# Two-layer trunk: gated recurrence, rotary attention, Fourier mixing, split-precision MLP

A Trainium2 kernel in Tile, and a series of changes to it. Each change is traced through the code, then its result is given.

Each layer is traced by generators that `weave` interleaves on a modelled tensor-engine clock `self.clk`: two `hgrn_levels` streams, a `side` stream for attention, and `main` for the projections, the Fourier mixer, the output projection and the MLP. Weights arrive one chunk ahead through `prefetch` and are held as high and low parts, and `mac3` accumulates their products in PSUM. The scalar and vector engines evacuate PSUM into SBUF; tiles of one tag share the slots that `BUFS` gives it in SBUF or `PBUFS` in PSUM. Named events in `self.evt` order the emission of the streams, while Tile derives semaphores and slot releases from the accesses. Each mixer leaves `gm` tiles in `self.mix`, which `out_proj` reads.

## The inputs

The reference program's inputs, by name, type and shape:

~~~text
x: float32 [1, 512, 1024]
positions: int32 [1, 512]
attn_norm_w: float32 [2, 1024]
w_in: float32 [2, 1024, 3072]
hgrn_lower_bounds: float32 [2, 2, 256]
w_out: float32 [2, 1024, 1024]
mlp_norm_w: float32 [2, 1024]
w_up: float32 [2, 1024, 4096]
w_down: float32 [2, 4096, 1024]
final_norm_w: float32 [1024]
~~~

## The kernel

This version passes the check below. Parts that the changes do not touch are left out, as marked.

~~~python
import math
from contextlib import ExitStack
import numpy as np
import concourse.bacc as bacc
import concourse.bass as bass
import concourse.tile as tile
from concourse import mybir
from concourse.bass_utils import run_bass_kernel_spmd
F32 = mybir.dt.float32
FR = mybir.dt.float32r
I32 = mybir.dt.int32
U8 = mybir.dt.uint8
AF = mybir.ActivationFunctionType
OP = mybir.AluOpType
PSUM = bass.MemoryType.PSUM
DRAM = bass.MemoryType.DRAM
D = 1024
S = 512
DEPTH = 2
DFF = 4096
P = 128
KT = D // P
EPS = 1e-6
NEG = -1e30
MAGIC = 12582912.0
NLEV = 5
COLD = 258
LN = (3.0, 3.5, 8.0)
LH = (5.0, 2.5, 2.0, 3.0, 1.0, 2.5)
LA = (5.0, 3.0, 0.8, 1.6)
LM = 2.0
HP = 400
DEEP = 2
START = "dqk{}1"
QUANT = 4
MANUAL = {mybir.EngineType.PE}
BUFS = {"gh": 9, "gm": 8, "ga": 10, "kl": 2, "th": 3, "tq": 3, "ta": 3, "rs": 6, "fss": 4, "ast": 3, "hw": 2,
        "wraw": 3, "wh": 2, "wl": 2, "xh": 1, "xl": 1, "rb": 1, "rr": 1, "pre": 2}
PBUFS = {"mm": 3, "sc": 2, "tr": 2, "pv": 1}
def _split12(a):
    a = np.asarray(a, np.float64)
    m, e = np.frexp(a)
    h = np.ldexp(np.rint(m * 4096.0), e - 12)
    l = (a - h).astype(np.float32).astype(np.float64)
    m, e = np.frexp(l)
    l = np.ldexp(np.rint(m * 4096.0), e - 12)
    return h.astype(np.float32), l.astype(np.float32)
def _constants():
    c = {}
    cf = np.zeros((P, 132), np.float32)
    cf[:, :128] = np.eye(P)
    cf[:, 128] = 1.0 / D
    cf[:64, 129] = 1.0 / 64
    cf[64:, 130] = 1.0 / 64
    inv = (10000.0 ** (-np.arange(0, 64, 2) / 64)).astype(np.float32)
    cf[:, 131] = np.tile(inv, 4)
    c["c_misc"] = cf
    u = np.arange(896)[None, :] - 384
    p = np.arange(P)[:, None]
# ... lines 60 to 63 left out
    c["c_lnc"] = lnc
    sel = np.zeros((P, 4, P), np.float32)
    for ch in range(4):
        for f in range(32):
            sel[32 * ch + f, ch, f::32] = 1.0
    c["c_sel"] = sel
    m = np.zeros((P, NLEV, 32), np.float32)
    s = (np.arange(P) % 32)[:, None]
# ... lines 72 to 89 left out
    c["c_d2"] = np.ascontiguousarray(np.stack([h[0], l[0], h[1], l[1]]).reshape(4, P, 4 * COLD))
    return c
def _inv2pi_parts():
    num = 159154943091895335768883763372514362034459645740456448747667344058896797634226535
    den = 10 ** len(str(num))
    out, tot = [], 0
    for sh in (14, 12, 12, 12, 12):
        num <<= sh
        q = num // den
        num -= q * den
        tot += sh
        out.append(float(q) * 2.0 ** (-tot))
    return out
class Trunk:
    def __init__(self, ctx, tc, t):
        self.tc, self.nc, self.t = tc, tc.nc, t
        pool = lambda name, bufs, **kw: ctx.enter_context(tc.tile_pool(name=name, bufs=bufs, **kw))
        self.cp = pool("cp", 1)
        self.ps = pool("ps", 1, space=PSUM)
        self.dr = pool("dr", 2, space=DRAM)
        self.clk = 0.0
        self.evt = {}
        self.wlist = self.weight_order()
        self.wnext = []
        self.fresh = []
        if True:
            self.run()
    def mm(self, out, a, b, **kw):
        n = 1
        for d in out.shape[1:]:
            n *= d
        rate = 2400.0 if b.dtype == FR else 600.0 * 128.0 / max(32, out.shape[0])
        self.clk += max(n / rate, 0.026)
        self.nc.tensor.matmul(out, a, b, **kw)
    def tp(self, out, a, ident):
        self.clk += 0.107
        self.nc.tensor.transpose(out, a, ident)
    def weave(self, streams):
        live = [[g, 0.0] for g in streams]
        while live:
            while self.fresh:
                live.insert(0, [self.fresh.pop(), 0.0])
            times = [self.evt.get(w, 1e9) if isinstance(w, str) else w for _, w in live]
            i = next((i for i, w in enumerate(times) if w <= self.clk), None)
            if i is None:
                i = min(range(len(live)), key=lambda j: times[j])
                assert times[i] < 1e9, [w for _, w in live]
                self.clk = times[i]
            try:
                live[i][1] = next(live[i][0])
            except StopIteration:
                live.pop(i)
    def psum(self, tag, name):
        return self.ps.tile([P, 512], F32, tag=tag, name=name, bufs=PBUFS[tag])
    def buf(self, tag, shape, name, dt=F32):
        return self.cp.tile(shape, dt, tag=tag, name=name, bufs=BUFS[tag])
    def xk(self, k):
        return self.x[k // 2][:, k % 2, :]
    def setup(self):
        nc, cp, t = self.nc, self.cp, self.t
        self.one = cp.tile([P, 1], F32, name="one")
        nc.vector.memset(self.one, 1.0)
        self.preload(AF.Exp, self.one)
        self.nw = cp.tile([P, 2, DEPTH, KT], F32, name="nw")
        nc.sync.dma_start(self.nw, t["nw"])
        lbp = cp.tile([P, DEPTH, 4], F32, name="lbp")
        nc.sync.dma_start(lbp, t["lb"])
        self.lower_bounds(lbp)
        self.new_x("in")
        for k in range(KT):
            nc.sync.dma_start(self.xk(k), t["x"][:, k, :])
            if k == 0:
                self.prefetch()
        self.misc = cp.tile([P, 132], F32, name="misc")
        nc.sync.dma_start(self.misc, t["c_misc"])
        self.ident = self.misc[:, 0:128]
    def preload(self, func, src):
        nc = self.nc
        self.nc.scalar.activation(self.buf("pre", [P, 1], f"pre{len(self.wlist)}_{func.name}"), src, func)
    def setup_mixers(self):
        nc, cp, t = self.nc, self.cp, self.t
        self.lnc = cp.tile([P, 896], F32, name="lnc")
        self.mask = cp.tile([P, NLEV, 32], U8, name="mask")
        pos_i = self.buf("tq", [P, P], "pos_i", I32)
        for c in range(4):
            nc.sync.dma_start(pos_i[32 * c:32 * c + 32], t["pos"][c:c + 1, :].to_broadcast([32, P]))
        mf = self.buf("tq", [P, NLEV, 32], "mask_f")
        nc.sync.dma_start(mf, t["c_mask"])
        sel = self.buf("ga", [P, 4, P], "sel")
        nc.sync.dma_start(sel, t["c_sel"])
        nc.sync.dma_start(self.lnc, t["c_lnc"])
        nc.vector.tensor_copy(self.mask, mf)
        self.rope_args = (pos_i, sel)
    def new_x(self, name):
        self.x = [self.buf("gh", [P, 2, S], f"x_{name}{i}") for i in range(KT // 2)]
    def lower_bounds(self, lbp):
        nc, cp = self.nc, self.cp
        m = cp.tile([P, 4], F32, name="lbm")
        e = cp.tile([P, DEPTH, 4], F32, name="lbe")
        r = cp.tile([P, 4], F32, name="lbr")
        self.lb = cp.tile([P, DEPTH, 4], F32, name="lbv")
        self.oml = cp.tile([P, DEPTH, 4], F32, name="oml")
        nc.vector.tensor_tensor(m, lbp[:, 0], lbp[:, 1], op=OP.max)
        nc.vector.tensor_tensor(e, lbp, m[:, None, :].to_broadcast([P, DEPTH, 4]), op=OP.subtract)
        nc.scalar.activation(e, e, AF.Exp)
        nc.vector.tensor_tensor(r, e[:, 0], e[:, 1], op=OP.add)
        nc.vector.reciprocal(r, r)
        nc.vector.tensor_tensor(e, e, r[:, None, :].to_broadcast([P, DEPTH, 4]), op=OP.mult)
        nc.vector.tensor_tensor(self.lb[:, 0], e[:, 0], e[:, 0], op=OP.subtract)
        nc.vector.tensor_tensor(self.lb[:, 1], e[:, 0], e[:, 1], op=OP.add)
        nc.vector.tensor_tensor(self.lb[:, 1], self.lb[:, 1], e[:, 0], op=OP.subtract)
        nc.vector.tensor_scalar(self.oml, self.lb, -1.0, 1.0, op0=OP.mult, op1=OP.add)
    def rope_tables(self, pos_i, sel):
        nc, cp = self.nc, self.cp
        v = nc.vector
        tl = self.buf("ga", [P, 8, P], "rope_t")
        ang, acc, prod, rnd, a2 = (tl[:, i, :] for i in range(5))
        trig = tl[:, 5:7, :]
        a1 = self.buf("ga", [P, P], "rope_a1", FR)
        v.tensor_copy(ang, pos_i)
        v.tensor_scalar(ang, ang, self.misc[:, 131:132], None, op0=OP.mult)
        v.tensor_copy(a1, ang)
        a1 = a1.bitcast(F32)
        v.tensor_tensor(a2, ang, a1, op=OP.subtract)
        c = _inv2pi_parts()
        v.tensor_scalar(acc, a1, c[4], None, op0=OP.mult)
        for a, k in ((a2, 3), (a1, 3), (a2, 2)):
            v.scalar_tensor_tensor(acc, a, c[k], acc, op0=OP.mult, op1=OP.add)
        for a, k in ((a1, 2), (a2, 1), (a1, 1), (a2, 0), (a1, 0)):
            v.tensor_scalar(prod, a, c[k], None, op0=OP.mult)
            v.tensor_scalar(rnd, prod, MAGIC, MAGIC, op0=OP.add, op1=OP.subtract)
            v.tensor_tensor(prod, prod, rnd, op=OP.subtract)
            v.tensor_tensor(acc, acc, prod, op=OP.add)
        rope = self.buf("ga", [P, 2, S], "rope")
        self.rope = self.dr.tile([P, 2, S], F32, tag="drope", name="drope", bufs=1)
        for i, off in enumerate((0.25, 0.0)):
            if off:
                v.tensor_scalar(prod, acc, off, None, op0=OP.add)
            else:
                v.tensor_copy(prod, acc)
            for _ in range(2):
                v.tensor_scalar(rnd, prod, MAGIC, MAGIC, op0=OP.add, op1=OP.subtract)
                v.tensor_tensor(prod, prod, rnd, op=OP.subtract)
            tr = trig[:, i, :]
            nc.scalar.activation(tr, prod, AF.Sin, scale=2.0 * math.pi)
            ps = self.psum("tr", f"rope_ps{i}")
            for ch in range(4):
                self.mm(ps[:, ch * P:(ch + 1) * P], sel[:, ch, :], tr, start=True, stop=True)
            nc.scalar.activation(rope[:, i, :], ps, AF.Copy)
        nc.scalar.dma_start(self.rope, rope)
    def weight_order(self):
        w, o = self.t, []
        for l in range(DEPTH):
            for i in (4, 0, 1, 5, 2, 3, 6, 7, 8, 9, 10, 11, 12, 13, 18, 19, 14, 15, 16, 17, 20, 21, 22, 23):
                o.append((w["w_in"][l, i], f"in{l}_{i}"))
            for i in range(2):
                o.append((i, f"fc{l}_{i}"))
            for m in range(KT):
                o.append((w["w_out"][l, m], f"wo{l}_{m}"))
            for hf in range(2):
                for f in range(16):
                    o.append((w["w_up"][l, 16 * hf + f], f"up{l}_{16 * hf + f}"))
                if l < DEPTH - 1:
                    for m in range(KT):
                        for c in range(2):
                            o.append((w["w_dn"][hf, m, c], f"dn{l}_{hf}{m}{c}"))
                else:
                    for q in range(4):
                        for c in range(4):
                            o.append((w["w_dt"][hf, q, c], f"dt{l}_{hf}{q}{c}"))
        return o
    def prefetch(self):
        nc = self.nc
        if not self.wlist:
            return
        src, name = self.wlist.pop(0)
        h = self.buf("wh", [P, 1032], f"wh_{name}", FR)
        l = self.buf("wl", [P, 1032], f"wl_{name}", FR)
        if isinstance(src, int):
            nc.gpsimd.dma_start(h, self.t["c_d2"][2 * src])
# ... lines 270 to 275 left out
        self.wnext.append((name, h, l))
    def weights(self, name, ahead=True):
        if not self.wnext:
            self.prefetch()
        n, h, l = self.wnext.pop(0)
        assert n == name, (n, name)
        if ahead and not self.wnext:
            self.prefetch()
        return h, l
    def mac3(self, out, triples, start, stop, by_tile=False):
# ... lines 286 to 293 left out
        for i, (a, b) in enumerate(seq):
            self.mm(out, a, b, start=start and i == 0, stop=stop and i == len(seq) - 1, skip_group_check=True)
            if i % QUANT == QUANT - 1:
                yield 0.0
# ... lines 298 to 311 left out
    def norm_operands(self, which, layer):
        nc = self.nc
        xh = self.buf("xh", [P, KT, S], f"xh{which}{layer}", FR)
        xl = self.buf("xl", [P, KT, S], f"xl{which}{layer}", FR)
        acc = self.buf("th", [P, S], f"nacc{which}{layer}")
        for k in range(KT):
# ... lines 318 to 332 left out
    def norm_stats(self, which, layer):
# ... lines 334 to 337 left out
        for it in range(4):
            self.mm(ps[:, it:it + 1], acc[:, it * P:(it + 1) * P], self.misc[:, 128:129], start=True, stop=True)
        with self.tc.high_priority():
            rcol = self.rsqrt_small(ps[:, 0:4], 4, f"n{which}{layer}")
            if which == 0:
# ... lines 343 to 345 left out
        for it in range(4):
            self.mm(ps2[:, it * P:(it + 1) * P], rcol[:, it:it + 1].to_broadcast([P, P]), self.ident,
                    start=True, stop=True)
        rb = self.buf("rb", [P, S], f"rb{which}{layer}")
        nc.scalar.activation(rb, ps2, AF.Copy)
        self.rcol, self.rb = rcol, rb
        self.evt[f"rb{which}{layer}"] = self.clk
    def proj_T(self, name, by_tile=False, tag="mm"):
        h, l = self.weights(name)
        ps = self.psum(tag, f"mm_{name}")
        yield from self.mac3(ps, [(h[:, k * P:(k + 1) * P], l[:, k * P:(k + 1) * P], self.xh[:, k, :], self.xl[:, k, :])
                                  for k in range(KT)], True, True, by_tile)
        return ps
    def proj_tok(self, names, name, xh, xl, evac, tags=("mm", "mm")):
# ... lines 360 to 371 left out
    def hgrn_proj(self, layer, p):
        nc = self.nc
        v = nc.vector
        tags = (("mm", "mm", "mm"), ("sc", "sc", "pv"))[p]
        zq = yield from self.proj_T(f"in{layer}_{4 + p}", p == 0, tags[0])
        zz = []
        self.fresh.append(self.hgrn_gates(layer, p, zq, zz))
        for j in range(2):
            zz.append((yield from self.proj_T(f"in{layer}_{2 * p + j}", False, tags[1 + j])))
        self.evt[f"zp{layer}{p}"] = self.clk
    def hgrn_gates(self, layer, p, zq, zz):
# ... lines 383 to 385 left out
        yield f"zp{layer}{p}"
        with self.tc.high_priority(offset=HP):
            qn = self.buf("th", [P, S], f"hqn{layer}{p}")
            v.tensor_tensor(qn, zq, self.rb, op=OP.mult)
# ... lines 390 to 415 left out
    def hgrn_pad(self, lv, k):
        for lo in (0, 64):
            half = lambda z: z[lo:lo + 64].rearrange("p j s -> p (j s)").rearrange("p (n e b) -> p n e b", e=2, b=1 << lv)[:, :, lo // 64, :]
            self.nc.scalar.activation(half(self.kp[lv]), half(k), AF.Copy)
    def hgrn_values(self, layer):
        nc = self.nc
        self.hv = self.buf("gm", [P, 4, 256], f"hv{layer}")
        self.gs = self.buf("gm", [P, 2, S], f"gs{layer}")
        def ev(it, ps):
            nc.scalar.activation(self.hv[:, it, :], ps, AF.Copy, scale=self.rcol[:, it:it + 1])
        yield from self.proj_tok([f"in{layer}_6", f"in{layer}_7"], f"hi{layer}",
                                 lambda k: self.xh[:, k, :], lambda k: self.xl[:, k, :], ev)
        self.evt[f"hv{layer}"] = self.clk + 1.0
    def hgrn_gate(self, layer, p):
        nc = self.nc
        v = nc.vector
        zg = yield from self.proj_T(f"in{layer}_{8 + p}")
        gn = self.buf("th", [P, S], f"hgn{layer}{p}")
        v.tensor_tensor(gn, zg, self.rb, op=OP.mult)
        sg = self.buf("th", [P, S], f"hgs{layer}{p}")
        nc.scalar.activation(sg, gn, AF.Sigmoid)
        v.tensor_tensor(self.gs[:, p, :], gn, sg, op=OP.mult)
        self.evt[f"hg{layer}{p}"] = self.clk + 1.0
    def hgrn_levels(self, layer, p):
# ... lines 440 to 448 left out
        def groups(ps, kk, qq):
            for j in range(2):
                for it in range(4):
                    for g in range(4):
                        c0 = it * P + g * 32
                        cc = j * 128 + it * 32
                        mm(ps[32 * g:32 * g + 32, cc:cc + 32], kk[:, j, c0:c0 + 32], qq[:, j, c0:c0 + 32],
                           start=True, stop=True, skip_group_check=True)
        ps = self.psum(tag, f"hd{layer}{p}")
        groups(ps, k, qq)
# ... lines 459 to 463 left out
        for lv in range(7):
# ... lines 465 to 467 left out
            elif blk == 32:
                hb = [self.psum(tag, f"hb{layer}{p}{j}") for j in range(2)]
                for j in range(2):
                    for it in range(4):
                        for w in range(2):
                            c0 = it * P + 64 * w
                            cs = slice(c0, c0 + 64)
                            mm(hb[j][64 * w:64 * w + 32, cs], k[0:64, j, c0:c0 + 32], q[0:64, j, cs], start=True, stop=True, skip_group_check=True)
                            mm(hb[j][64 * w + 32:64 * w + 64, cs], k[64:128, j, c0 + 32:c0 + 64], q[64:128, j, cs], start=True, stop=True, skip_group_check=True)
            else:
                for j in range(2):
                    for it in range(4):
                        c0, c1, c2 = it * P, it * P + 64, it * P + 128
                        mm(hb[j][0:64, c1:c2], k[0:64, j, c0:c1], q[0:64, j, c1:c2], start=True, stop=True, skip_group_check=True)
                        mm(hb[j][64:128, c0:c1], k[64:128, j, c1:c2], q[64:128, j, c0:c1], start=True, stop=True, skip_group_check=True)
                for j in range(2):
                    nc.scalar.activation(at[:, j].rearrange("p a b -> p (a b)"), hb[j], AF.Copy)
            nb = S // blk
            te = tot.rearrange("p (n e) -> p n e", e=2)
            if lv > 0:
# ... lines 488 to 491 left out
                te = tot.rearrange("p (n e) -> p n e", e=2)
            with self.tc.high_priority(offset=HP):
                for z, odd, lo in ((k, 0, 0), (k, 1, 64), (q, 1, 0), (q, 0, 64)):
                    zv = z[lo:lo + 64].rearrange("p j s -> p (j s)").rearrange("p (n e b) -> p n e b", e=2, b=blk)
# ... lines 496 to 517 left out
            ps = self.psum(tag, f"hk{layer}{p}{j}")
            for a in range(4):
                self.tp(ps[:, a * P:(a + 1) * P], k[:, j, a * P:(a + 1) * P], self.ident)
            nc.scalar.activation(kt[:, j].rearrange("p a b -> p (a b)"), ps, AF.Copy)
        yield self.clk + LH[2]
        yield f"hv{layer}"
        ps = self.psum(("tr", "sc")[p], f"hs{layer}{p}")
        pss = ps.rearrange("p (j a c) -> p j a c", j=2, a=4)
        for j in range(2):
            h = 2 * p + j
            for a in range(3):
                for dr in range(2):
                    lo = 64 * dr
                    mm(pss[lo:lo + 64, j, a + dr, :], kt[:, j, a + dr, lo:lo + 64], self.hv[:, a + dr, 64 * h:64 * h + 64],
                       start=True, stop=True, skip_group_check=True)
        v.tensor_copy(st[0:64, :, 1, :], pss[0:64, :, 0, :])
        v.tensor_copy(st[64:128, :, 2, :], pss[64:128, :, 3, :])
        for j in range(2):
            for a in (1, 2):
                v.scalar_tensor_tensor(st[0:64, j, a + 1, :], st[0:64, j, a, :], new[0:64, j, a:a + 1], pss[0:64, j, a, :],
                                       op0=OP.mult, op1=OP.add)
                b = 3 - a
                v.scalar_tensor_tensor(st[64:128, j, b - 1, :], st[64:128, j, b, :], new[64:128, j, b:b + 1], pss[64:128, j, b, :],
                                       op0=OP.mult, op1=OP.add)
        yield self.clk + LH[3]
        po = self.psum("pv", f"ho{layer}{p}")
        for it in range(4):
            ss = slice(it * P, (it + 1) * P)
            for j in range(2):
                h = 2 * p + j
                mm(po[64 * j:64 * j + 64, ss], self.hv[:, it, 64 * h:64 * h + 64], at[:, j, it, :],
                   start=it == 0, stop=False, skip_group_check=True)
            for j in range(2):
                mm(po[64 * j:64 * j + 64, ss], st[:, j, it, :], q[:, j, ss], start=False, stop=it == 3, skip_group_check=True)
        sq = self.buf("ta", [P, S], f"hsq{layer}{p}")
        nc.scalar.activation(sq, po, AF.Square)
        yield self.clk + LH[4]
        pn = self.psum(("tr", "sc")[p], f"hn{layer}{p}")
        for it in range(4):
            mm(pn[:, 2 * it:2 * it + 2], sq[:, it * P:(it + 1) * P], self.misc[:, 129:131], start=True, stop=True)
        r = self.rsqrt_small(pn[:, 0:8], 8, f"h{layer}{p}")
        yield self.clk + LH[5]
        yield f"hg{layer}{p}"
        pb = self.psum(("tr", "sc")[p], f"hbc{layer}{p}")
        for it in range(4):
            for j in range(2):
                mm(pb[64 * j:64 * j + 64, it * P:(it + 1) * P], r[:, 2 * it + j:2 * it + j + 1].to_broadcast([P, 64]), self.ident,
                   start=True, stop=True, skip_group_check=True)
        rg = self.buf("ta", [P, S], f"hrg{layer}{p}")
        v.tensor_tensor(rg, self.gs[:, p, :], pb, op=OP.mult)
        og = self.buf("ta", [P, S], f"hog{layer}{p}")
        v.tensor_tensor(og, rg, po, op=OP.mult)
        self.mix_in(layer, p, og)
        self.evt[f"ho{layer}{p}"] = self.clk
    def mix_in(self, layer, k, val):
        m = self.buf("gm", [P, 2, S], f"mix{layer}{k}", FR)
        self.nc.scalar.activation(m[:, 0, :], val, AF.Copy)
        self.nc.vector.tensor_tensor(m[:, 1, :], val, m[:, 0, :].bitcast(F32), op=OP.subtract)
        self.mix[k] = m
        self.evt[f"mix{layer}{k}"] = self.clk + LM
    def rope_scale(self, layer):
        nc = self.nc
        self.rr = self.buf("rr", [P, 2, S], f"rr{layer}")
        nc.scalar.dma_start(self.rr, self.rope)
        for i in range(2):
            nc.gpsimd.tensor_tensor(self.rr[:, i, :], self.rr[:, i, :], self.rb, op=OP.mult)
    def attn_qk(self, layer, g, which):
        nc = self.nc
        v = nc.vector
        base = 10 + 4 * g + 2 * which
        p1 = yield from self.proj_T(f"in{layer}_{base}")
        p2 = yield from self.proj_T(f"in{layer}_{base + 1}")
        cos, sin = self.rr[:, 0, :], self.rr[:, 1, :]
        sc = 0.125 if which == 0 else 1.0
        hh = self.buf("ga", [P, 2, S], f"qkh{which}{layer}{g}", FR)
        ll = self.buf("ga", [P, 2, S], f"qkl{which}{layer}{g}", FR)
        dd = self.dr.tile([4, 192, S], F32, tag=f"d{which}", name=f"d{which}{layer}{g}")
        dl = self.dr.tile([4, 64, S], F32, tag="dl", name=f"dl{layer}{g}") if which else None
        for i, (a, b, op) in enumerate(((p1, p2, OP.subtract), (p2, p1, OP.add))):
            ta = self.buf("tq", [P, S], f"ra{which}{layer}{g}{i}")
            tb = self.buf("tq", [P, S], f"rb{which}{layer}{g}{i}")
            v.tensor_tensor(ta, a, cos, op=OP.mult)
            v.tensor_tensor(tb, b, sin, op=OP.mult)
            v.tensor_tensor(ta, ta, tb, op=op)
            nc.scalar.activation(hh[:, i, :], ta, AF.Copy, scale=sc)
            v.scalar_tensor_tensor(ll[:, i, :], ta, sc, hh[:, i, :].bitcast(F32), op0=OP.mult, op1=OP.subtract)
        hs, ls = (b.bitcast(F32).rearrange("p i t -> p (i t)") for b in (hh, ll))
        row = lambda d, a: d[:, a:a + 64, :].rearrange("h (r i) t -> h r (i t)", i=2)
        for a, b in (((64, hs), (128, ls), (0, ls)) if which == 0 else ((0, hs), (64, hs))):
            nc.sync.dma_start(row(dd, a), b)
        if which:
            nc.sync.dma_start(row(dl, 0), ls)
        return dd, dl
    def attn_proj(self, layer, g):
        nc = self.nc
        dq = yield from self.attn_qk(layer, g, 0)
        dk = yield from self.attn_qk(layer, g, 1)
        self.dqk[g] = (dq[0], dk[0], dk[1])
        self.evt[f"dqk{layer}{g}"] = self.clk + 4.0
        va = self.buf("ga", [P, 4, 256], f"va{layer}{g}")
        def ev(it, ps):
            nc.scalar.activation(va[:, it, :], ps, AF.Copy, scale=self.rcol[:, it:it + 1])
        yield from self.proj_tok([f"in{layer}_{18 + 2 * g}", f"in{layer}_{19 + 2 * g}"], f"cv{layer}{g}",
                                 lambda k: self.xh[:, k, :], lambda k: self.xl[:, k, :], ev)
        self.va[g] = va
        self.evt[f"va{layer}{g}"] = self.clk + 1.0
    def attn_load(self, layer, g, pr):
        nc = self.nc
        if pr:
            yield f"qk{layer}{g}0"
        yield f"dqk{layer}{g}"
        hs = slice(2 * pr, 2 * pr + 2)
        qs = self.buf("ga", [P, 2, S], f"qs{layer}{g}{pr}", FR)
        ks = self.buf("ga", [P, 2, S], f"ks{layer}{g}{pr}", FR)
        kl = self.buf("kl", [P, S], f"kl{layer}{g}{pr}", FR)
        dq, dk, dl = self.dqk[g]
        dq2 = dq[hs].rearrange("a r t -> (a r) t")
        nc.gpsimd.dma_start(qs, bass.AP(tensor=dq2.tensor, offset=dq2.offset + 64 * S, ap=[[S, P], [P * S, 2], [1, S]]))
        nc.gpsimd.dma_start(ks, dk[hs, 0:P, :].rearrange("a r t -> r a t"))
        nc.gpsimd.dma_start(kl, dl[hs].rearrange("a r t -> (a r) t"))
        self.qk[g, pr] = (qs, ks, kl)
        self.evt[f"qk{layer}{g}{pr}"] = max(self.clk, self.evt[f"dqk{layer}{g}"]) + LA[0]
    def attn_heads(self, layer):
        nc = self.nc
        v, mm = nc.vector, self.mm
# ... lines 643 to 645 left out
        def score(i):
# ... lines 647 to 651 left out
            sc = self.psum("sc", f"sc{nm}")
            mm(sc, qs[:, j, ss], ks[:, j, :], start=True, stop=False)
            mm(sc, qs[lo, j, ss], kl[lo], start=False, stop=True)
            tt = self.buf("ta", [P, S], f"at{nm}")
            st4 = self.buf("ast", [P, 4], f"ast{nm}")
# ... lines 657 to 663 left out
        def turn(i):
            g, pr, it, j = tiles[i]
            if j == 0:
                pts[i // 2] = self.buf("ga", [P, 2, 4, P], f"pt{layer}{g}{pr}{it}")
            pt, tt = pts[i // 2], sc_t.pop(i)
            tr = self.psum("tr", f"at_tr{layer}{g}{pr}{j}{it}")
            for jt in range(4):
                self.tp(tr[:, jt * P:(jt + 1) * P], tt[:, jt * P:(jt + 1) * P], self.ident)
            nc.scalar.activation(pt[:, j], tr.rearrange("p (a b) -> p a b", b=P), AF.Copy)
            ready["t", i] = self.clk + LA[2]
        def value(i):
# ... lines 675 to 679 left out
            for jt in range(4):
                for j in range(2):
                    hh = 2 * pr + j
                    mm(o[64 * j:64 * j + 64, ss], va[:, jt, 64 * hh:64 * hh + 64], pt[:, j, jt, :],
                       start=it == 0 and jt == 0, stop=jt == 3, skip_group_check=True)
            if it == 3:
                self.mix_in(layer, 4 + 2 * g + pr, o)
# ... lines 687 to 689 left out
        while vi < n // 2:
# ... lines 691 to 698 left out
            if si < n and si - ti < DEEP and (si // 2 - vi) < 3:
                g, pr, it, j = tiles[si]
                w = 0.0
                if it == 0 and j == 0:
                    w = max(self.evt.get(f"{e}", never) for e in (f"qk{layer}{g}{pr}", f"va{layer}{g}", START.format(layer)))
                if w < never:
                    pick.append((w, 0))
            if not pick:
                yield f"qk{layer}{g}{pr}"
                yield f"va{layer}{g}"
                yield START.format(layer)
                continue
            now = [c for w, c in pick if w <= self.clk]
# ... lines 712 to 730 left out
    def fourier(self, layer):
        nc, t = self.nc, self.t
        v = nc.vector
        us = []
        d1 = self.buf("tq", [P, 2, 256], f"d1{layer}", FR)
        nc.gpsimd.dma_start(d1, t["c_d1"].rearrange("h p a b -> p h (a b)"))
        for p in range(2):
            pu = yield from self.proj_T(f"in{layer}_{22 + p}")
            u = self.buf("gh", [P, 2, S], f"fu{layer}{p}", FR)
            nc.scalar.activation(u[:, 0, :], pu, AF.Copy)
            v.tensor_tensor(u[:, 1, :], pu, u[:, 0, :].bitcast(F32), op=OP.subtract)
# ... lines 742 to 744 left out
        for it in range(4):
            ps = self.psum("mm", f"f1{layer}{it}")
            ss = slice(it * P, (it + 1) * P)
            for p in range(2):
                yield from self.mac3(ps[:, p * 256:(p + 1) * 256], [(us[p][:, 0, ss], us[p][:, 1, ss], d1[:, 0, :], d1[:, 1, :])], p == 0, True)
            tm = self.buf("th", [P, S], f"ft{layer}{it}")
            nc.scalar.activation(tm, ps, AF.Copy, scale=self.rcol[:, it:it + 1])
            a = self.buf("gh", [P, 2, 2, 256], f"fab{layer}{it}", FR)
            nc.scalar.activation(a[:, 0].rearrange("p a b -> p (a b)"), tm, AF.Copy)
            v.tensor_tensor(a[:, 1].rearrange("p a b -> p (a b)"), tm, a[:, 0].rearrange("p a b -> p (a b)").bitcast(F32), op=OP.subtract)
# ... lines 755 to 758 left out
        for i in range(2):
            ch, cl = self.weights(f"fc{layer}_{i}")
            for p in range(2):
                ps = self.psum("mm", f"f2{layer}{p}{i}")
                yield from self.mac3(ps[:, 0:COLD], [(ab[it][:, 0, p, i * P:(i + 1) * P], ab[it][:, 1, p, i * P:(i + 1) * P],
                                                     ch[:, it * COLD:(it + 1) * COLD], cl[:, it * COLD:(it + 1) * COLD]) for it in range(4)], True, True)
                pq[p][i] = ps
                if i == 1:
                    qq = self.buf("th", [P, S], f"fq{layer}{p}")
                    nc.scalar.activation(qq[:, 0:257], pq[p][1][:, 0:257], AF.Copy)
                    yy = self.buf("th", [P, S], f"fy{layer}{p}")
                    v.tensor_tensor(yy[:, 0:257], pq[p][0][:, 0:257], qq[:, 0:257], op=OP.subtract)
                    v.tensor_tensor(yy[:, 511:256:-1], pq[p][0][:, 1:256], qq[:, 1:256], op=OP.add)
                    self.mix_in(layer, 2 + p, yy)
                    yield self.clk + (1.5 if p == 0 else 0.0)
    def side(self, layer):
        yield f"ho{layer}0"
        yield f"ho{layer}1"
        self.fresh.append(self.attn_load(layer, 0, 0))
        self.fresh.append(self.attn_load(layer, 0, 1))
        yield from self.attn_heads(layer)
    def main(self, layer):
        nc = self.nc
        self.mix = [None] * 8
        self.dqk, self.qk, self.va = {}, {}, {}
        self.kp = [self.buf("ga", [P, 2, S], f"kp{layer}{lv}") for lv in range(NLEV)]
        for lv in range(NLEV):
            nc.gpsimd.memset(self.kp[lv], 0.0)
        self.norm_operands(0, layer)
        self.fresh.append(self.norm_stats(0, layer))
        if layer == 0:
            self.setup_mixers()
        yield from self.hgrn_proj(layer, 0)
        yield from self.hgrn_proj(layer, 1)
        yield from self.hgrn_values(layer)
        yield from self.hgrn_gate(layer, 0)
        yield from self.hgrn_gate(layer, 1)
        if layer == 0:
            with self.tc.issue_after(self.late.ins):
                self.rope_tables(*self.rope_args)
        self.rope_scale(layer)
        yield from self.attn_proj(layer, 0)
        yield from self.attn_proj(layer, 1)
        yield from self.fourier(layer)
        yield from self.out_proj(layer)
        yield from self.mlp(layer)
    def out_mac(self, ps, h, l, ks):
        return self.mac3(ps, [(h[:, k * P:(k + 1) * P], l[:, k * P:(k + 1) * P], self.mix[k][:, 0, :], self.mix[k][:, 1, :])
                              for k in ks], 0 in ks, KT - 1 in ks)
    def out_proj(self, layer):
        nc = self.nc
        src = self.t["x"] if layer == 0 else self.spill
        self.new_x(f"a{layer}")
        part = []
        for m in range(KT):
            if m == 0:
                for i in range(2):
                    h, l = self.weights(f"wo{layer}_{i}", i == 0)
                    ps = self.psum("mm", f"mo{layer}{i}")
                    yield from self.out_mac(ps, h, l, (0, 1, 2, 3, 4, 5))
                    part.append((h, l, ps))
                for k in (6, 7):
                    yield f"mix{layer}{k}"
# ... lines 822 to 834 left out
    def mlp_act(self, layer, f, ps):
        nc = self.nc
        r = self.buf("ta", [P, S], f"mr{layer}{f}")
        nc.vector.scalar_tensor_tensor(r, ps, 0.0, self.rb, op0=OP.max, op1=OP.mult)
        a = self.buf("ga" if f % 16 < 10 else "gm", [P, 2, S], f"ma{layer}{f}", FR)
        nc.scalar.activation(r, r, AF.Square)
        nc.scalar.activation(a[:, 0, :], r, AF.Copy)
        nc.vector.tensor_tensor(a[:, 1, :], r, a[:, 0, :].bitcast(F32), op=OP.subtract)
        return a
    def mlp(self, layer):
# ... lines 845 to 851 left out
        for half in range(2):
# ... lines 853 to 860 left out
            if last:
                if half == 0:
                    yield "xtok"
                if half == 1:
                    fw = self.buf("gm", [P, D], "fw")
                    nc.sync.dma_start(fw, self.t["fw"].to_broadcast([P, D]))
                    xo = [self.buf("gm", [P, D], f"fo{it}") for it in range(4)]
                    ss = [self.buf("fss", [P, 8], f"fss{it}") for it in range(4)]
                for q in range(4):
                    def ev(it, ps, q=q):
                        cs = slice(q * 256, (q + 1) * 256)
                        d = self.xt[it][:, cs]
                        nc.vector.tensor_tensor(d, d, ps, op=OP.add)
                        if half == 1:
                            st = ss[it]
                            o = xo[it][:, cs]
                            nc.scalar.activation(o, d, AF.Square, accum_out=st[:, q:q + 1])
                            if q == 3:
                                r = self.final_scale(it, st)
                            nc.vector.tensor_tensor(o, d, fw[:, cs], op=OP.mult)
                            if 0 < q < 3:
                                nc.vector.tensor_tensor(st[:, q:q + 1], st[:, q:q + 1], st[:, q - 1:q], op=OP.add)
                            if q == 3:
                                nc.scalar.activation(xo[it][:, 0:512], xo[it][:, 0:512], AF.Copy, scale=r)
                                nc.sync.dma_start(self.t["out"][it * P:(it + 1) * P, 0:512], xo[it][:, 0:512])
                                nc.vector.tensor_scalar(xo[it][:, 512:], xo[it][:, 512:], r, None, op0=OP.mult)
                                nc.sync.dma_start(self.t["out"][it * P:(it + 1) * P, 512:], xo[it][:, 512:])
# ... lines 888 to 898 left out
    def x_tok(self):
        nc = self.nc
        yield self.clk + 20.0
        for it in range(4):
            for hf in range(2):
                ps = self.psum("tr", f"xt{it}{hf}")
                for k in range(4):
                    self.tp(ps[:, k * P:(k + 1) * P], self.xk(4 * hf + k)[:, it * P:(it + 1) * P], self.ident)
                nc.vector.tensor_copy(self.xt[it][:, hf * 512:(hf + 1) * 512], ps)
                yield self.clk + 4.0
        self.evt["xtok"] = self.clk
    def final_scale(self, it, st):
        v = self.nc.vector
        m, s, y, e = (st[:, i:i + 1] for i in (4, 5, 6, 7))
        v.tensor_tensor(s, st[:, 2:3], st[:, 3:4], op=OP.add)
        v.tensor_scalar(m, s, 1.0 / D, EPS, op0=OP.mult, op1=OP.add)
        self.nc.scalar.activation(s, m, AF.Sqrt)
        v.reciprocal(y, s)
        v.tensor_tensor(e, y, y, op=OP.mult)
        v.tensor_tensor(e, e, m, op=OP.mult)
        v.tensor_scalar(e, e, -0.5, 1.5, op0=OP.mult, op1=OP.add)
        v.tensor_tensor(y, y, e, op=OP.mult)
        return y
    def run(self):
        self.setup()
        for layer in range(DEPTH):
            self.weave([self.hgrn_levels(layer, 0), self.hgrn_levels(layer, 1), self.side(layer), self.main(layer)])
            if layer + 1 < DEPTH:
                self.spill = self.dr.tile([P, KT, S], F32, tag="spill", name=f"spill{layer}", bufs=1)
                for k in range(KT // 2):
                    self.nc.gpsimd.dma_start(self.spill[:, 2 * k:2 * k + 2, :], self.x[k])
# ... lines 930 to 939 left out
    def chunk_T(w, cols):
        k = w.shape[0] // P
        return w[:, cols].reshape(k, P, len(cols)).transpose(1, 0, 2).reshape(P, -1)
    def chunk_tok(w, cols, k0):
        return chunk_T(w[k0 * P:(k0 + 4) * P], cols)
# ... lines 945 to 962 left out
                    cols = np.concatenate([b + 64 * (4 * g + h) + 32 * hf + r(32) for h in range(4)])
                    ch.append(chunk_T(w, cols))
        for g in range(2):
            for c in range(2):
                ch.append(chunk_tok(w, cv + 256 * g + r(256), 4 * c))
        for p in range(2):
            ch.append(chunk_T(w, bu + P * p + r(P)))
        for i, c in enumerate(ch):
            out[l, i] = c
    a["w_in"] = out
    w_out = np.asarray(w_out)
    a["w_out"] = cc(w_out.reshape(DEPTH, KT, P, KT, P).transpose(0, 3, 2, 1, 4).reshape(DEPTH, KT, P, 1024))
    w_up = np.asarray(w_up)
    a["w_up"] = cc(w_up.reshape(DEPTH, KT, P, 32, P).transpose(0, 3, 2, 1, 4).reshape(DEPTH, 32, P, 1024))
    w_down = np.asarray(w_down)
    a["w_dn"] = cc(w_down[0].reshape(2, 2, 8, P, KT, P).transpose(0, 4, 1, 3, 2, 5).reshape(2, KT, 2, P, 1024))
    a["w_dt"] = cc(w_down[1].reshape(2, 4, 4, P, 4, 256).transpose(0, 4, 1, 3, 2, 5).reshape(2, 4, 4, P, 1024))
    a.update(_constants())
    return a
def build(arrays):
    nc = bacc.Bacc("TRN2", target_bir_lowering=False, num_devices=1)
    t = {}
    for name, a in arrays.items():
        t[name] = nc.dram_tensor(f"in_{name}", a.shape, mybir.dt.from_np(a.dtype), kind="ExternalInput").ap()
    t["out"] = nc.dram_tensor("out_0", (S, D), F32, kind="ExternalOutput").ap()
    with tile.TileContext(nc, schedule_with_timeline_sim=True) as tc:
        with ExitStack() as ctx:
            Trunk(ctx, tc, t)
    return nc
def kernel(**inputs):
    arrays = _layout(**inputs)
    nc = build(arrays)
    r = run_bass_kernel_spmd(nc, [{f"in_{k}": v for k, v in arrays.items()}], core_ids=[0])
    return np.asarray(r.results[0]["out_0"]).reshape(1, S, D)
~~~

## The check

Each version is built for the chip and then run in the instruction-level simulator with its race detector on. The run must end, and the outputs must be finite and agree with the reference within bounds. A version can fail by a data race (a PSUM bank conflict among them), a semaphore race, a deadlock, NaN or inf, wrong values, a read of memory that it has not written, or a refusal by the build. The simulator fills memory that was never written with NaN and refuses most reads of bytes that still belong to an earlier tile. Tile gives a tile its slot at its first write; tiles of one tag take their slots in the order in which the code first writes them, while other ready work may be reordered; a deadlock over slots is found when the kernel is built.

## Change 1, to the kernel above

This one passes the check and is taken as given; a later change starts from it.

~~~diff
--- before.py
+++ after.py
@@ -112,7 +112,7 @@
         self.wlist = self.weight_order()
         self.wnext = []
         self.fresh = []
-        if True:
+        with tc.manual_schedule(engines=MANUAL):
             self.run()
     def mm(self, out, a, b, **kw):
         n = 1
@@ -985,7 +985,7 @@
     for name, a in arrays.items():
         t[name] = nc.dram_tensor(f"in_{name}", a.shape, mybir.dt.from_np(a.dtype), kind="ExternalInput").ap()
     t["out"] = nc.dram_tensor("out_0", (S, D), F32, kind="ExternalOutput").ap()
-    with tile.TileContext(nc, schedule_with_timeline_sim=True) as tc:
+    with tile.TileContext(nc) as tc:
         with ExitStack() as ctx:
             Trunk(ctx, tc, t)
     return nc
~~~

## Change 2, to the kernel above

~~~diff
--- before.py
+++ after.py
@@ -175,7 +175,7 @@
             nc.sync.dma_start(pos_i[32 * c:32 * c + 32], t["pos"][c:c + 1, :].to_broadcast([32, P]))
         mf = self.buf("tq", [P, NLEV, 32], "mask_f")
         nc.sync.dma_start(mf, t["c_mask"])
-        sel = self.buf("ga", [P, 4, P], "sel")
+        sel = self.buf("gm", [P, 4, P], "sel")
         nc.sync.dma_start(sel, t["c_sel"])
         nc.sync.dma_start(self.lnc, t["c_lnc"])
         nc.vector.tensor_copy(self.mask, mf)
~~~

The change allocates the rope selection tile `sel` under the tag `gm` instead of `ga`. Two things are to be checked: whether `sel`, `hv`, `gs` and the `mix` tiles can pass through the eight `gm` slots with no release depending on a tile queued behind it, and whether the `ga` tiles, with `sel` gone from their sequence, still each get a slot that earlier work frees.

`sel` is filled by DMA in `setup_mixers`, so it is the first `gm` tile; `hv` and `gs` follow, then eight `mix` tiles, eleven for eight slots. The first eight need no release, so only the last three `mix` tiles wait. Only four `mix` tiles come from outside attention, so by the sixth at least two attention tiles have been written. `side` starts attention after `ho{layer}0` and `ho{layer}1`, and `START` asks for `dqk{}1`, which `main` sets after rope.

The last readers of `hv` (the second `po`), `gs` (the second `rg`) and `sel` (the `rope_ps` matmuls) are therefore all traced earlier, and none reads a waiting `mix` tile. Three releases meet three waiters. `sel` takes 2 KiB of a 4 KiB slot, so the tag does not grow.

In `ga` the printed sequence is now five `kp`, `rope_t`, `rope_a1` and `rope`, eight of ten slots. The first `qkh` and `qkl` fill the ten. The next pair follows the last readers of `rope_t`, `rope_a1` and `rope`, the last being `nc.scalar.dma_start(self.rope, rope)`. Later `ga` tiles keep the order that they have in the sound kernel, with one tile fewer ahead of them, so no waiter gains a dependency.

Verdict: it passes the check.

Result: the version passed the check.

## Change 3, to the kernel above

~~~diff
--- before.py
+++ after.py
@@ -202,10 +202,10 @@
     def rope_tables(self, pos_i, sel):
         nc, cp = self.nc, self.cp
         v = nc.vector
-        tl = self.buf("ga", [P, 8, P], "rope_t")
+        tl = self.buf("gm", [P, 8, P], "rope_t")
         ang, acc, prod, rnd, a2 = (tl[:, i, :] for i in range(5))
         trig = tl[:, 5:7, :]
-        a1 = self.buf("ga", [P, P], "rope_a1", FR)
+        a1 = self.buf("gm", [P, P], "rope_a1", FR)
         v.tensor_copy(ang, pos_i)
         v.tensor_scalar(ang, ang, self.misc[:, 131:132], None, op0=OP.mult)
         v.tensor_copy(a1, ang)
~~~

The change allocates the rope scratch tiles `rope_t` and `rope_a1` under the tag `gm` instead of `ga`, leaving `sel` and `rope` in `ga`. Two things are to be checked: whether `rope_t` and `rope_a1` get `gm` slots among `hv`, `gs` and the `mix` tiles without a circular wait, and whether `rope` and the `ga` tiles after it still get slots that earlier work frees.

`hv`, `gs`, `rope_t`, `rope_a1` and eight `mix` tiles make twelve `gm` tiles in layer 0, for eight slots. The rope pair is written in `main` straight after the gates, before the attention and Fourier projections, with at most `hv`, `gs` and the two recurrence `mix` tiles ahead, so it needs no release. Its first write, `v.tensor_copy(ang, pos_i)`, needs the four DMAs into `pos_i` and the already traced `self.late`, and reads no `mix` tile; by first-write order it also follows any `mix` tile written ahead of it, which needs no release either.

The last four `mix` tiles wait. Four `mix` tiles come from outside attention, so the fifth is or follows an attention tile, hence both `ho` events and `dqk{}1`. By then the last readers of `hv`, `gs`, `rope_t` and `rope_a1` are all traced: four releases for four waiters, with no circle. `rope_t` is 8 × 128 × 4 = 4096 bytes, the size of a `[P, 2, S]` slot.

`ga` now holds five `kp`, `sel` and `rope`, seven of ten, so `rope` waits for no release. The first `qkh`, `qkl` and the second `qkh` fill the ten. After them, `sel` is freed by `rope_ps`, `rope` by its DMA store, and each `qkh`/`qkl` pair by `nc.sync.dma_start`, all traced before the next waiter.

Verdict: it passes the check.

Result: the version passed the check.

## Change 4, on top of change 1

~~~diff
--- before.py
+++ after.py
@@ -31,7 +31,7 @@
 LM = 2.0
 HP = 400
 DEEP = 2
-START = "dqk{}1"
+START = "ho{}1"
 QUANT = 4
 MANUAL = {mybir.EngineType.PE}
 BUFS = {"gh": 9, "gm": 8, "ga": 10, "kl": 2, "th": 3, "tq": 3, "ta": 3, "rs": 6, "fss": 4, "ast": 3, "hw": 2,
@@ -240,7 +240,7 @@
     def weight_order(self):
         w, o = self.t, []
         for l in range(DEPTH):
-            for i in (4, 0, 1, 5, 2, 3, 6, 7, 8, 9, 10, 11, 12, 13, 18, 19, 14, 15, 16, 17, 20, 21, 22, 23):
+            for i in (4, 0, 1, 5, 2, 3, 6, 7, 18, 19, 20, 21, 8, 9, 10, 11, 12, 13, 14, 15, 16, 17, 22, 23):
                 o.append((w["w_in"][l, i], f"in{l}_{i}"))
             for i in range(2):
                 o.append((i, f"fc{l}_{i}"))
@@ -609,11 +609,12 @@
             nc.sync.dma_start(row(dl, 0), ls)
         return dd, dl
     def attn_proj(self, layer, g):
-        nc = self.nc
         dq = yield from self.attn_qk(layer, g, 0)
         dk = yield from self.attn_qk(layer, g, 1)
         self.dqk[g] = (dq[0], dk[0], dk[1])
         self.evt[f"dqk{layer}{g}"] = self.clk + 4.0
+    def attn_values(self, layer, g):
+        nc = self.nc
         va = self.buf("ga", [P, 4, 256], f"va{layer}{g}")
         def ev(it, ps):
             nc.scalar.activation(va[:, it, :], ps, AF.Copy, scale=self.rcol[:, it:it + 1])
@@ -791,6 +792,8 @@
         yield from self.hgrn_proj(layer, 0)
         yield from self.hgrn_proj(layer, 1)
         yield from self.hgrn_values(layer)
+        yield from self.attn_values(layer, 0)
+        yield from self.attn_values(layer, 1)
         yield from self.hgrn_gate(layer, 0)
         yield from self.hgrn_gate(layer, 1)
         if layer == 0:
~~~

The change moves the attention value projections, with their weights, to just before `hgrn_gate`, and sets `START` to `ho{}1`. Two things are to be checked: whether the first `po` can release the `pv` slot without gate or `pb` matmuls emitted after the second `po`, and whether `va`, `rope_t`, `rope_a1` and `rope` get `ga` slots without waiting on tensor-engine work ordered behind them.

`PBUFS` gives `pv` one slot. The first `po` is last read by `v.tensor_tensor(og, rg, po, op=OP.mult)`; `rg` reads `self.gs`, which `hgrn_gate(layer, 0)` makes from chunk 8. After `zp{layer}1`, `main` now emits chunks 6, 7, 18, 19, 20 and 21 before chunk 8: 31 of clock, at three products per term, where 10 stood. The second `hgrn_levels` waits for `hv{layer}`, set after chunk 7, then for `LH[3]`, 3.0, and writes `po`. Before that `po` it waits for neither `hg` nor `ho{layer}0`, and `weave` lists it ahead of `main`; taking `LH[0]` once and `LH[1]` for each of seven levels, it gets there about 28 of clock after `zp{layer}1`. Its `po` is emitted during the value projections, ahead of chunk 8.

`MANUAL` fixes that order. The second `po` waits for `pv`, one of one held by the first `po`; that slot waits for `og`, `og` for `gs`, and `gs` for chunk 8's matmuls, queued behind the second `po`. The two `wh` slots stay with chunks 20 and 21, whose matmuls are stuck there too.

In `ga`, five `kp`, `sel`, two `va`, `rope_t` and `rope_a1` fill ten slots, and `rope` could take that of `rope_a1`, freed by vector work. The circle in `pv` closes first.

Verdict: it deadlocks.

Result: the version deadlocked.

~~~text
DeadlockException: Deadlock detected!
Tile wh_in0_8_1471 (needed by I-1475, InstActivation from kernel.py::274) is waiting for a slot of tag 'wh' of pool 'cp' (bufs=2); all of that tag's slots are held by wh_in0_20_1270, wh_in0_21_1375.
Tile wr_in0_11_1695 (needed by I-1696, InstDMACopy from kernel.py::273) is waiting for a slot of tag 'wraw' of pool 'cp' (bufs=3); all of that tag's slots are held by wr_in0_10_1582, wr_in0_8_1473, wr_in0_9_1546.
Tile ho01_1444 (needed by I-1445, InstMatmult from kernel.py::123) is waiting for a slot of tag 'pv' of pool 'ps' (bufs=1); all of that tag's slots are held by ho00_1185.
If the tiles on a line above must be live at the same time, raise bufs= for their tag or give some of them another tag.
  line 997, in kernel: nc = build(arrays)
  line 991, in build: with tile.TileContext(nc) as tc:
~~~

## Change 5, to the kernel above

~~~diff
--- before.py
+++ after.py
@@ -31,7 +31,7 @@
 LM = 2.0
 HP = 400
 DEEP = 2
-START = "dqk{}1"
+START = "ho{}1"
 QUANT = 4
 MANUAL = {mybir.EngineType.PE}
 BUFS = {"gh": 9, "gm": 8, "ga": 10, "kl": 2, "th": 3, "tq": 3, "ta": 3, "rs": 6, "fss": 4, "ast": 3, "hw": 2,
@@ -240,7 +240,7 @@
     def weight_order(self):
         w, o = self.t, []
         for l in range(DEPTH):
-            for i in (4, 0, 1, 5, 2, 3, 6, 7, 8, 9, 10, 11, 12, 13, 18, 19, 14, 15, 16, 17, 20, 21, 22, 23):
+            for i in (4, 0, 1, 5, 2, 3, 6, 7, 18, 19, 20, 21, 8, 9, 10, 11, 12, 13, 14, 15, 16, 17, 22, 23):
                 o.append((w["w_in"][l, i], f"in{l}_{i}"))
             for i in range(2):
                 o.append((i, f"fc{l}_{i}"))
@@ -609,11 +609,12 @@
             nc.sync.dma_start(row(dl, 0), ls)
         return dd, dl
     def attn_proj(self, layer, g):
-        nc = self.nc
         dq = yield from self.attn_qk(layer, g, 0)
         dk = yield from self.attn_qk(layer, g, 1)
         self.dqk[g] = (dq[0], dk[0], dk[1])
         self.evt[f"dqk{layer}{g}"] = self.clk + 4.0
+    def attn_values(self, layer, g):
+        nc = self.nc
         va = self.buf("ga", [P, 4, 256], f"va{layer}{g}")
         def ev(it, ps):
             nc.scalar.activation(va[:, it, :], ps, AF.Copy, scale=self.rcol[:, it:it + 1])
@@ -791,6 +792,8 @@
         yield from self.hgrn_proj(layer, 0)
         yield from self.hgrn_proj(layer, 1)
         yield from self.hgrn_values(layer)
+        yield from self.attn_values(layer, 0)
+        yield from self.attn_values(layer, 1)
         yield from self.hgrn_gate(layer, 0)
         yield from self.hgrn_gate(layer, 1)
         if layer == 0:
@@ -985,7 +988,7 @@
     for name, a in arrays.items():
         t[name] = nc.dram_tensor(f"in_{name}", a.shape, mybir.dt.from_np(a.dtype), kind="ExternalInput").ap()
     t["out"] = nc.dram_tensor("out_0", (S, D), F32, kind="ExternalOutput").ap()
-    with tile.TileContext(nc, schedule_with_timeline_sim=True) as tc:
+    with tile.TileContext(nc) as tc:
         with ExitStack() as ctx:
             Trunk(ctx, tc, t)
     return nc
~~~

The change moves the attention value projections, with their weights, to just before `hgrn_gate`, sets `START` to `ho{}1`, and drops `schedule_with_timeline_sim=True`. Two things are to be checked: whether the `ga` tiles from `kp` and `sel` through `va` to `rope` get slots in first-write order without a circular wait, and whether the single `pv` slot passes from each `po` to the next without one.

In `ga` the order is five `kp`, `sel`, two `va`, `rope_t`, `rope_a1`: ten tiles for ten slots. `rope` is the eleventh, first written by `nc.scalar.activation(rope[:, i, :], ps, AF.Copy)`. The last reader of `rope_a1` is in the second vector loop, traced before that and independent of `rope`. Its slot passes on, so `ga` has no circle.

`pv` has one slot, and the first `po` keeps it until `og` reads it, after `yield f"hg{layer}{p}"`. `hg{layer}0` now comes after `hgrn_values`, four value chunks and the gate projection, about 20 of clock later than it stood. The second `hgrn_levels` comes to its `po` after its seven levels, `hv{layer}` and `LH[3]`, 3.0. Taking `LH[0]` once and `LH[1]` per level, that is about 28 of clock after `zp{layer}1`, and `hg{layer}0` stands at about 37 after it, so `weave` emits that `po` before the first `og`.

The tensor engine may reorder here, but `sq`, `rg` and `og` share tag `ta`. `sq` follows `po` with no yield, so the first writes stand as first `hsq`, second `hsq`, first `hrg`, first `hog`. The second `po` waits for the first `hog`; that waits its turn behind the second `hsq`, which reads the second `po`. Free `ta` slots cannot help, and `pv` stays held.

Verdict: it deadlocks.

Result: the version deadlocked.

~~~text
DeadlockException: Deadlock detected!
Tile ho01_1442 (needed by I-1443, InstMatmult from kernel.py::123) is waiting for a slot of tag 'pv' of pool 'ps' (bufs=1); all of that tag's slots are held by ho00_1183.
Tile xo01_2996 (needed by I-2997, InstDMACopy from kernel.py::836) is waiting for a slot of tag 'tq' of pool 'cp' (bufs=3); all of that tag's slots are held by ra1010_2220, ra1011_2227, xo00_2987.
Tile wh_wo0_2_2981 (needed by I-2985, InstActivation from kernel.py::274) is waiting for a slot of tag 'wh' of pool 'cp' (bufs=2); all of that tag's slots are held by wh_wo0_0_2731, wh_wo0_1_2825.
Tile wr_wo0_5_3069 (needed by I-3070, InstDMACopy from kernel.py::273) is waiting for a slot of tag 'wraw' of pool 'cp' (bufs=3); all of that tag's slots are held by wr_wo0_2_2983, wr_wo0_3_3001, wr_wo0_4_3035.
[cut]
~~~
